# A change to a kernel

A Trainium2 kernel in Tile for eight cores. Each change is traced through the code before it is run; then its result is given, and at the end why.

## The inputs

From the reference program:

~~~python
D_MODEL = 1024
BATCH = 1
SEQ = 256
DEPTH = 2
CTX_LEN = 256
GRID_W = 64
N_MIXERS = 4
ALPHA = (2 * DEPTH) ** 0.25
BETA = (8 * DEPTH) ** -0.25
LN_EPS = 1e-5
ATT_HEADS = 8
ATT_HEAD_DIM = D_MODEL // (2 * ATT_HEADS)
ROPE_THETA = 10000.0
Q_BLOCK = 128
POOL_WINDOWS = (2, 4, 8, 16)
POOL_GROUP = D_MODEL // len(POOL_WINDOWS)
FFT_GROUPS = 4
FFT_GROUP = D_MODEL // FFT_GROUPS
HY_BANDS = 16
HY_EMB = 2 * HY_BANDS + 1
HY_FILTER_HIDDEN = 64
HY_TARGET = 1e-2
HY_FAST = 0.3
HY_SLOW = 1.5
N_EXPERTS = 16
N_GROUPS = 4
EXPERTS_PER_GROUP = N_EXPERTS // N_GROUPS
TOP_K = 2
D_EXPERT = 1024
MOE_BLOCK = 256
kernel_name = "hybrid_diffusion_interleaved_moe_trunk"
~~~

The reference program's inputs, by name, type and shape, before any split over the cores:

~~~text
x: bfloat16 [1, 256, 1024]
c: bfloat16 [1, 1024]
ctx: bfloat16 [1, 256, 1024]
c_ctx: bfloat16 [1024]
mod_w: bfloat16 [2, 1024, 6144]
mod_b: bfloat16 [2, 6144]
ln_g: bfloat16 [2, 2, 1024]
ln_b: bfloat16 [2, 2, 1024]
attn_wqkv: bfloat16 [1, 1024, 3072]
attn_wo: bfloat16 [1, 1024, 1024]
attn_lam: bfloat16 [1, 4, 64]
attn_subln: bfloat16 [1, 128]
pool_w: bfloat16 [1, 4, 256, 256]
pool_scale: bfloat16 [1, 1024]
fnet_w: bfloat16 [0, 1024, 1024]
fnet_b: bfloat16 [0, 1024]
hy_win: bfloat16 [0, 1024, 3072]
hy_bin: bfloat16 [0, 3072]
hy_conv_w: bfloat16 [0, 3, 3072]
hy_conv_b: bfloat16 [0, 3072]
hy_f1: bfloat16 [0, 33, 64]
hy_fb1: bfloat16 [0, 64]
hy_f2: bfloat16 [0, 64, 64]
hy_fb2: bfloat16 [0, 64]
hy_f3: bfloat16 [0, 64, 2048]
hy_freq: bfloat16 [0, 64]
hy_skip: bfloat16 [0, 1024]
hy_wo: bfloat16 [0, 1024, 1024]
hy_bo: bfloat16 [0, 1024]
router_w: bfloat16 [1024, 16]
router_b: bfloat16 [16]
moe_wg: bfloat16 [2, 16, 1024, 1024]
moe_wu: bfloat16 [2, 16, 1024, 1024]
moe_wd: bfloat16 [2, 16, 1024, 1024]
~~~

## The kernel

This version passes the check below.

~~~python
import math
import numpy as np
import ml_dtypes
from concourse import mybir
import concourse.bass as bass
S8 = ("core_a", "core_b", "hbm")
GROUPS = [list(range(8))]
BF = mybir.dt.bfloat16
F32 = mybir.dt.float32
ALU = mybir.AluOpType
ACTF = mybir.ActivationFunctionType
AX = mybir.AxisListType
C = 128
ALPHA = 4 ** 0.25
EPS = 1e-5
LAM_INIT = 0.8 - 0.6 * math.exp(0.0)
def input_shard_spec():
    return {
        "c": (None, S8),
        "c_ctx": (S8,),
        "mod_w": (None, S8, None),
        "attn_wo": (None, S8, None),
        "moe_wg": (None, S8, None, None),
        "moe_wu": (None, S8, None, None),
        "moe_wd": (None, S8, None, None),
    }
def _tables():
    bf = ml_dtypes.bfloat16
    t = np.arange(256)
    half = 32
    inv = 10000.0 ** (-np.arange(0, half, 2, dtype=np.float32) / half)
    ar = (t // 64).astype(np.float32)[:, None] * inv
    ac = (t % 64).astype(np.float32)[:, None] * inv
    ang = np.concatenate([ar, ar, ac, ac], axis=-1)
    cos = np.cos(ang).T
    sin = np.sin(ang).T
    rope = np.concatenate([np.tile(cos, (2, 1)), np.tile(sin, (2, 1))], axis=1)
    perm = np.zeros((128, 128), np.float32)
    for m in range(128):
        b = m % 32
        if b < 16:
            perm[m + 16, m] = -1.0
        else:
            perm[m - 16, m] = 1.0
    ident = np.eye(128, dtype=np.float32)
    tri = (np.arange(128)[:, None] < np.arange(128)[None, :])
    p = np.arange(128)
    tok = [32 * (p // 16) + 16 * i + p % 16 for i in range(2)]
    order = lambda a, b: a < b
    iota = np.tile(np.arange(128, dtype=np.float32), (128, 1))
    consts = np.concatenate([ident, perm, tri.astype(np.float32), iota, rope], axis=1)
    pool = np.zeros((8, 128, 2, 4, 32), np.float32)
    for g, win in enumerate((2, 4, 8, 16)):
        A = np.zeros((256, 256), np.float64)
        for q in range(256):
            lo = min(max(q - win // 2, 0), 256)
            hi = min(max(q - win // 2 + win, 0), 256)
            A[q, lo:hi] += 1.0 / (hi - lo)
            A[q, q] -= 1.0
        for s in range(8):
            for i in range(2):
                pool[s, :, i, g, :] = A[32 * s:32 * s + 32][:, tok[i]].T
    return consts.astype(bf), pool.reshape(8, 128, 256).astype(bf)
def kernel(tc, ins, outs):
    nc = tc.nc
    consts_np, pool_np = _tables()
    consts_d = nc.inline_tensor(consts_np, name="k_consts")
    pool_d = nc.inline_tensor(pool_np, name="k_pool")
    pid = nc.sync.partition_id()
    V, A, G, PE, SP = nc.vector, nc.scalar, nc.gpsimd, nc.tensor, nc.sync
    def exchange(dst, src, **kw):
        with tc.collective(replica_groups=GROUPS, shared_outs=[dst], sems=1) as cc:
            (recv,) = cc.sems
            cc.remote_dma_broadcast_einops(dst, src, remote_sem=recv, **kw)
            cc.wait_inc(recv, 16, acquire=[dst])
    with tc.sbuf_pool(name="sb", bufs=1) as sb, tc.sbuf_pool(name="wp", bufs=32) as wp, tc.psum_pool(name="pp", bufs=8) as pp:
        ea_cm = tc.sbuf_pool(name="ea", bufs=1)
        ea = ea_cm.__enter__()
        cnt = [0]
        def bank(dt=F32):
            cnt[0] += 1
            return pp.tile([128, 512 if dt == F32 else 1024], dt, tag="b", name=f"bk{cnt[0]}")
        pools = [sb]
        def T(shape, dt, name):
            return pools[-1].tile(shape, dt, name=name)
        cT = T([128, 2], BF, "cT")
        A.dma_start(out=cT[:, 0:1], in_=ins["c"].rearrange("o p -> p o"))
        A.dma_start(out=cT[:, 1:2], in_=ins["c_ctx"].rearrange("(p o) -> p o", o=1))
        def load_mod(l, q):
            w = wp.tile([128, 2048], BF, tag="w", name=f"mw{l}{q}")
            SP.dma_start(out=w[:], in_=ins["mod_w"][l][:, 2048 * q:2048 * q + 2048])
            return w
        modw = [[load_mod(0, 0)], []]
        mslice = lambda l, j: modw[l][j // 16][:, 128 * (j % 16):128 * (j % 16) + 128]
        xr = wp.tile([128, 2, 1024], BF, tag="w", name="xr")
        cr = wp.tile([128, 2, 1024], BF, tag="w", name="cr")
        kc = T([128, 1024], BF, "kc")
        A.dma_start(out=kc[:], in_=consts_d[:, :])
        SP.dma_start(out=xr[:], in_=ins["x"][0].rearrange("(i p) d -> p i d", p=128))
        SP.dma_start(out=cr[:], in_=ins["ctx"][0].rearrange("(i p) d -> p i d", p=128))
        rowsA = ea.tile([128, 128], BF, name="rowsA")
        rowsB = ea.tile([41, 128], BF, name="rowsB")
        A.dma_start(out=rowsA[0:96], in_=ins["mod_b"].rearrange("l (s d) -> (l s) d", d=128))
        A.dma_start(out=rowsA[96:128], in_=ins["ln_g"].rearrange("l j (k d) -> (l j k) d", d=128))
        A.dma_start(out=rowsB[0:32], in_=ins["ln_b"].rearrange("l j (k d) -> (l j k) d", d=128))
        A.dma_start(out=rowsB[32:40], in_=ins["pool_scale"].rearrange("o (k d) -> (o k) d", d=128))
        A.dma_start(out=rowsB[40:41], in_=ins["attn_subln"][:, :])
        wqkv = ea.tile([128, 8, 3, 128], BF, name="wqkv")
        for s in range(3):
            SP.dma_start(
                out=wqkv[:, :, s, :],
                in_=ins["attn_wqkv"][0][:, bass.ds(pid * 128 + s * 1024, 128)].rearrange("(k p) f -> p k f", p=128),
            )
        xown = ea.tile([32, 1024], BF, name="xown")
        SP.dma_start(out=xown[:], in_=ins["x"][0][bass.ds(pid * 32, 32), :])
        poolA = T([128, 2, 4, 32], BF, "poolA")
        SP.dma_start(out=poolA[:].rearrange("p a b c -> p (a b c)"), in_=pool_d[bass.ds(pid, 1)].rearrange("o p f -> (o p) f"))
        lamb = ea.tile([128, 256], BF, name="lamb")
        A.dma_start(out=lamb[:], in_=ins["attn_lam"].rearrange("o a b -> o (a b)").broadcast_to([128, 256]))
        rwb = T([128, 8, 16], BF, "rwb")
        A.dma_start(out=rwb[:], in_=ins["router_w"].rearrange("(k p) e -> p k e", p=128))
        rbb = T([1, 16], BF, "rbb")
        A.dma_start(out=rbb[:], in_=ins["router_b"].rearrange("(o e) -> o e", o=1))
        modw[0] += [load_mod(0, 1), load_mod(0, 2)]
        wo = T([128, 1024], BF, "wo")
        SP.dma_start(out=wo[:], in_=ins["attn_wo"][0])
        def load_experts(l):
            res = []
            for e in range(2):
                mats = []
                for m in ("moe_wg", "moe_wu", "moe_wd"):
                    src = ins[m][l, e].rearrange("(k p) f -> p k f", p=128)
                    ch = []
                    for q in range(4):
                        w = wp.tile([128, 2, 1024], BF, tag="w", name=f"w{l}{e}{m}{q}")
                        SP.dma_start(out=w[:], in_=src[:, 2 * q:2 * q + 2, :])
                        ch.append(w)
                    mats.append(ch)
                res.append(mats)
            return res
        W0 = load_experts(0)
        ident = kc[:, 0:128]
        permT = kc[:, 128:256]
        tri = kc[:, 256:384]
        iota = kc[:, 384:512]
        cosT = kc[:, 512:768]
        sinT = kc[:, 768:1024]
        ones = T([128, 128], BF, "ones")
        V.memset(ones[:], 1.0)
        onesD = T([128, 128], BF, "onesD")
        V.memset(onesD[:], 1.0 / 1024)
        mhalf = T([128, 32], F32, "mhalf")
        V.memset(mhalf[:], -0.5)
        ones1 = T([1, 32], F32, "ones1")
        V.memset(ones1[:], 1.0)
        th = T([128, 2], F32, "th")
        A.activation(out=th[:], in_=cT[:], func=ACTF.Tanh, scale=0.5)
        s1 = T([128, 2], F32, "s1")
        V.scalar_tensor_tensor(out=s1[:], in0=th[:], scalar=1.0, in1=cT[:], op0=ALU.add, op1=ALU.mult)
        sc = T([128, 2], BF, "sc")
        V.tensor_scalar(out=sc[:], in0=s1[:], scalar1=0.5, scalar2=None, op0=ALU.mult)
        b = bank()
        for j in range(16):
            PE.matmul(b[:, 2 * j:2 * j + 2], mslice(0, j), sc[:], start=True, stop=True)
        mA = T([128, 32], F32, "mA")
        V.tensor_copy(mA[:], b[:, 0:32])
        mAall = T([128, 8, 32], F32, "mAall")
        exchange(mAall[:], mA[:], repeat="R p f -> S p R f")
        mAs = T([128, 16, 2], F32, "mAs")
        V.tensor_reduce(out=mAs[:].rearrange("p a b -> p (a b)"), in_=mAall[:].rearrange("p r f -> p f r"), axis=AX.X, op=ALU.add)
        constT = T([128, 169], F32, "constT")
        b = bank(BF)
        PE.transpose(b[:, 0:128], rowsA[:], ident)
        PE.transpose(b[:, 128:169], rowsB[:], ident[0:41, 0:41])
        V.tensor_copy(constT[:], b[:, 0:169])
        modb = lambda l: constT[:, l * 48:l * 48 + 48]
        lng = lambda l, j: constT[:, 96 + (l * 2 + j) * 8:96 + (l * 2 + j) * 8 + 8]
        lnb = lambda l, j: constT[:, 128 + (l * 2 + j) * 8:128 + (l * 2 + j) * 8 + 8]
        psc = constT[:, 160:168]
        subln = T([128, 1], F32, "subln")
        V.tensor_scalar(out=subln[:], in0=constT[:, 168:169], scalar1=1.0 - LAM_INIT, scalar2=None, op0=ALU.mult)
        mod1 = T([128, 2, 16], F32, "mod1")
        for v in range(2):
            V.tensor_add(mod1[:, v], mAs[:, :, v], modb(0)[:, 0:16])
            V.tensor_scalar(out=mod1[:, v, 8:16], in0=mod1[:, v, 8:16], scalar1=1.0, scalar2=None, op0=ALU.add)
        xT = ea.tile([128, 8, 512], BF, name="xT")
        for k2 in range(4):
            b = bank(BF)
            for kk in range(2):
                k = 2 * k2 + kk
                for i in range(2):
                    PE.transpose(b[:, kk * 512 + i * 128:kk * 512 + i * 128 + 128], xr[:, i, k * 128:k * 128 + 128], ident)
                    PE.transpose(b[:, kk * 512 + 256 + i * 128:kk * 512 + 256 + i * 128 + 128], cr[:, i, k * 128:k * 128 + 128], ident)
            eng = V.tensor_copy if k2 % 2 == 0 else A.copy
            eng(xT[:, 2 * k2:2 * k2 + 2, :], b[:].rearrange("p (a f) -> p a f", a=2))
        hT = ea.tile([128, 8, 512], BF, name="hT")
        for k in range(8):
            V.tensor_scalar(out=hT[:, k, 0:256], in0=xT[:, k, 0:256], scalar1=mod1[:, 0, 8 + k:9 + k], scalar2=mod1[:, 0, k:k + 1], op0=ALU.mult, op1=ALU.add)
            A.activation(out=hT[:, k, 256:512], in_=xT[:, k, 256:512], func=ACTF.Identity, scale=mod1[:, 1, 8 + k:9 + k], bias=mod1[:, 1, k:k + 1])
        b = bank(BF)
        for k in range(8):
            PE.transpose(b[:, 32 * k:32 * k + 32], xown[:, 128 * k:128 * k + 128], ident[0:32, 0:32])
        xa = T([128, 256], F32, "xa0")
        V.tensor_scalar(out=xa[:], in0=b[:, 0:256], scalar1=ALPHA, scalar2=None, op0=ALU.mult)
        lp = ea.tile([128, 2, 64], F32, name="lp")
        lv = lamb[:].rearrange("p (a b d) -> p a b d", a=2, b=2)
        V.tensor_mul(lp[:], lv[:, :, 0, :], lv[:, :, 1, :])
        ls = T([128, 2], F32, "ls")
        V.tensor_reduce(out=ls[:], in_=lp[:], axis=AX.X, op=ALU.add)
        le = T([128, 2], F32, "le")
        A.activation(out=le[:], in_=ls[:], func=ACTF.Exp)
        nlam = T([128, 1], F32, "nlam")
        V.tensor_sub(nlam[:], le[:, 1:2], le[:, 0:1])
        V.tensor_scalar(out=nlam[:], in0=nlam[:], scalar1=-LAM_INIT, scalar2=None, op0=ALU.add)
        bq = bank()
        bk = bank()
        for k in range(8):
            PE.matmul(bq[:, 0:256], wqkv[:, k, 0, :], hT[:, k, 0:256], start=(k == 0), stop=(k == 7))
        for k in range(8):
            PE.matmul(bk[:], wqkv[:, k, 1, :], hT[:, k, :], start=(k == 0), stop=(k == 7))
        qk = ea.tile([128, 512], BF, name="qk")
        A.copy(qk[:, 0:256], bq[:, 0:256])
        A.copy(qk[:, 256:512], bk[:, 0:256])
        kr = ea.tile([128, 512], BF, name="kr")
        qr = ea.tile([128, 256], BF, name="qr")
        A.copy(kr[:, 256:512], bk[:, 256:512])
        br = bank()
        PE.matmul(br[:, 0:256], permT, qk[:, 0:256], start=True, stop=True)
        PE.matmul(br[:, 256:512], permT, qk[:, 256:512], start=True, stop=True)
        t1 = ea.tile([128, 2, 256], F32, name="t1")
        t2 = ea.tile([128, 2, 256], F32, name="t2")
        V.tensor_mul(t1[:, 0], bq[:, 0:256], cosT)
        V.tensor_mul(t1[:, 1], bk[:, 0:256], cosT)
        V.tensor_mul(t2[:, 0], br[:, 0:256], sinT)
        V.tensor_mul(t2[:, 1], br[:, 256:512], sinT)
        G.tensor_add(qr[:], t1[:, 0], t2[:, 0])
        V.tensor_add(kr[:, 0:256], t1[:, 1], t2[:, 1])
        bv = bank()
        for kt in range(4):
            for k in range(8):
                PE.matmul(bv[:, 128 * kt:128 * kt + 128], hT[:, k, 128 * kt:128 * kt + 128], wqkv[:, k, 2, :], start=(k == 0), stop=(k == 7))
        vs = ea.tile([128, 512], BF, name="vs")
        A.copy(vs[:], bv[:])
        pr = ea.tile([128, 2, 2, 512], BF, name="pr")
        dg = ea.tile([128, 2, 2, 128], BF, name="dg")
        st = ea.tile([128, 4, 4], F32, name="st")
        for i in range(2):
            for n in range(2):
                u = 2 * i + n
                bs = bank()
                PE.matmul(bs[:], qr[64 * n:64 * n + 64, 128 * i:128 * i + 128], kr[64 * n:64 * n + 64, :], start=True, stop=True)
                V.reduce_max(out=st[:, u, 0:1], in_=bs[:], axis=AX.X)
                V.tensor_scalar(out=st[:, u, 1:2], in0=st[:, u, 0:1], scalar1=-0.125, scalar2=None, op0=ALU.mult)
                A.activation(out=pr[:, i, n], in_=bs[:], func=ACTF.Exp, scale=0.125, bias=st[:, u, 1:2], accum_out=st[:, u, 2:3])
                V.reciprocal(st[:, u, 3:4], st[:, u, 2:3])
                if n == 1:
                    V.tensor_mul(st[:, u, 3:4], st[:, u, 3:4], nlam[:])
                V.tensor_scalar(out=dg[:, i, n], in0=ident, scalar1=st[:, u, 3:4], scalar2=None, op0=ALU.mult)
        aT = ea.tile([128, 4, 256], BF, name="aT")
        for k2 in range(2):
            b = bank()
            for kk in range(2):
                kt = 2 * k2 + kk
                for i in range(2):
                    for n in range(2):
                        PE.matmul(b[:, kk * 256 + i * 128:kk * 256 + i * 128 + 128], pr[:, i, n, 128 * kt:128 * kt + 128], dg[:, i, n], start=(n == 0), stop=(n == 1))
            (V.tensor_copy if k2 == 0 else A.copy)(aT[:, 2 * k2:2 * k2 + 2, :], b[:].rearrange("p (a f) -> p a f", a=2))
        bo = bank()
        for i in range(2):
            for kt in range(4):
                PE.matmul(bo[:, 128 * i:128 * i + 128], aT[:, kt, 128 * i:128 * i + 128], vs[:, 128 * kt:128 * kt + 128], start=(kt == 0), stop=(kt == 3))
        osq = ea.tile([128, 128], F32, name="osq")
        rs = T([128, 2], F32, "rs")
        on = ea.tile([128, 2, 128], BF, name="on")
        for i in range(2):
            A.activation(out=osq[:], in_=bo[:, 128 * i:128 * i + 128], func=ACTF.Square, accum_out=rs[:, i:i + 1])
        rs2 = T([128, 2], F32, "rs2")
        V.tensor_scalar(out=rs2[:], in0=rs[:], scalar1=1.0 / 128, scalar2=EPS, op0=ALU.mult, op1=ALU.add)
        rs3 = T([128, 2], F32, "rs3")
        G.tensor_tensor(out=rs3[:], in0=rs2[:], in1=mhalf[:, 0:2], op=ALU.pow)
        b = bank(BF)
        for i in range(2):
            V.tensor_scalar(out=on[:, i], in0=bo[:, 128 * i:128 * i + 128], scalar1=rs3[:, i:i + 1], scalar2=None, op0=ALU.mult)
            PE.transpose(b[:, 128 * i:128 * i + 128], on[:, i], ident)
        oT = T([128, 256], BF, "oT")
        V.tensor_scalar(out=oT[:], in0=b[:, 0:256], scalar1=subln[:], scalar2=None, op0=ALU.mult)
        ea_cm.__exit__(None, None, None)
        la_cm = tc.tile_pool(name="la", bufs=1, reuse_waits="tile")
        la = la_cm.__enter__()
        mB = T([128, 80], F32, "mB")
        b = bank()
        for j in range(32):
            PE.matmul(b[:, j:j + 1], mslice(0, 16 + j), sc[:, 0:1], start=True, stop=True)
        V.tensor_copy(mB[:, 0:32], b[:, 0:32])
        mBall = T([128, 8, 32], F32, "mBall")
        exchange(mBall[:], mB[:, 0:32], repeat="R p f -> S p R f")
        M0 = T([128, 48], F32, "M0")
        V.tensor_reduce(out=M0[:, 16:48], in_=mBall[:].rearrange("p r f -> p f r"), axis=AX.X, op=ALU.add)
        V.tensor_add(M0[:, 16:48], M0[:, 16:48], modb(0)[:, 16:48])
        abuf = T([128, 8, 8, 32], BF, "abuf")
        arecv = T([128, 8, 256], BF, "arecv")
        def send_partial(banks):
            for q, bb in enumerate(banks):
                eng = V.tensor_copy if q % 2 == 0 else A.copy
                eng(abuf[:, :, 2 * q:2 * q + 2, :].rearrange("p s k t -> p k s t"), bb[:].rearrange("p (k s t) -> p k s t", k=2, s=8))
            exchange(arecv[:], abuf[:].rearrange("p s k t -> p s (k t)"), rearrange="R p S f -> S p R f")
            b = bank()
            for r in range(8):
                PE.matmul(b[:, 0:256], ident, arecv[:, r, :], start=(r == 0), stop=(r == 7))
            return b
        def bc(v):
            return v.unsqueeze(2).to_broadcast([128, 8, 32])
        def small(name, op):
            t = T([128, 8], F32, name)
            op(t[:])
            return t
        def r8(ap):
            return ap.rearrange("p (k t) -> p k t", k=8)
        lncnt = [0]
        def layer_norm(by, gate, xa_in):
            n = lncnt[0]
            lncnt[0] += 1
            yg = sb.tile([128, 256], F32, name=f"yg{n}", tag="yg")
            V.tensor_mul(r8(yg[:]), r8(by[:, 0:256]), bc(gate[:]))
            u = sb.tile([128, 256], F32, name=f"u{n}", tag="u")
            V.tensor_add(u[:], yg[:], xa_in[:])
            ub = sb.tile([128, 2, 256], BF, name=f"ub{n}", tag="ub")
            V.tensor_copy(ub[:, 0], u[:])
            A.activation(out=ub[:, 1], in_=u[:], func=ACTF.Square)
            b = bank()
            for k in range(8):
                PE.matmul(b[:, 0:64].rearrange("p (a t) -> p a t", a=2), onesD[:], ub[:, :, 32 * k:32 * k + 32], start=(k == 0), stop=(k == 7))
            mu = sb.tile([128, 64], F32, name=f"mu{n}", tag="mu")
            V.tensor_copy(mu[:], b[:, 0:64])
            var = sb.tile([128, 32], F32, name=f"var{n}", tag="var")
            V.tensor_mul(var[:], mu[:, 0:32], mu[:, 0:32])
            V.tensor_sub(var[:], mu[:, 32:64], var[:])
            V.tensor_scalar(out=var[:], in0=var[:], scalar1=0.0, scalar2=EPS, op0=ALU.max, op1=ALU.add)
            rstd = sb.tile([128, 32], F32, name=f"rstd{n}", tag="rstd")
            G.tensor_tensor(out=rstd[:], in0=var[:], in1=mhalf[:], op=ALU.pow)
            xc = sb.tile([128, 256], F32, name=f"xc{n}", tag="xc")
            bt = lambda ap: ap.unsqueeze(1).to_broadcast([128, 8, 32])
            V.tensor_sub(r8(xc[:]), r8(u[:]), bt(mu[:, 0:32]))
            xn = sb.tile([128, 256], F32, name=f"xn{n}", tag="xn")
            V.tensor_mul(r8(xn[:]), r8(xc[:]), bt(rstd[:]))
            return xn
        def affine(xn, g, b_, dt, name, eng=None):
            eng = eng or V
            t = sb.tile([128, 256], F32, name=name + "_t", tag="aff_t" + ("v" if eng is V else "g"))
            eng.tensor_mul(r8(t[:]), r8(xn[:]), bc(g))
            o = T([128, 256], dt, name)
            eng.tensor_add(r8(o[:]), r8(t[:]), bc(b_))
            return o
        def rows_allgather(hf, name):
            hb = la.tile([128, 256], BF, name=name + "_hb", tag="hb")
            A.copy(hb[:], hf[:])
            b = bank(BF)
            for k in range(8):
                PE.transpose(b[0:32, 128 * k:128 * k + 128], hb[:, 32 * k:32 * k + 32], ident)
            hr = la.tile([32, 1024], BF, name=name + "_hr", tag="hr")
            V.tensor_copy(hr[:, 0:512], b[0:32, 0:512])
            A.copy(hr[:, 512:1024], b[0:32, 512:1024])
            ha = la.tile([128, 2, 1024], BF, name=name + "_ha", tag="ha")
            exchange(ha[:], hr[:], repeat="R (i t) f -> S (R t) i f", sizes={"t": 16})
            return ha
        rwf = T([128, 8, 16], F32, "rwf")
        G.tensor_copy(rwf[:], rwb[:])
        rbf = T([1, 16], F32, "rbf")
        G.tensor_copy(rbf[:], rbb[:])
        def moe(l, h2, W):
            nm = f"m{l}"
            rt = lambda shape, dt, name: la.tile(shape, dt, name=nm + name, tag="mo_" + name)
            b = bank()
            for k in range(8):
                PE.matmul(b[0:32, 0:16], h2[:, 32 * k:32 * k + 32], rwf[:, k, :], start=(k == 0), stop=False)
            PE.matmul(b[0:32, 0:16], ones1[:], rbf[:], start=False, stop=True)
            ha = rows_allgather(h2, nm)
            mx = rt([32, 1], F32, "mx")
            V.reduce_max(out=mx[:], in_=b[0:32, 0:16], axis=AX.X, negate=True)
            ee = rt([32, 4, 4], F32, "ee")
            A.activation(out=ee[:].rearrange("p a b -> p (a b)"), in_=b[0:32, 0:16], func=ACTF.Exp, bias=mx[:])
            m1 = rt([32, 4], F32, "m1")
            V.tensor_reduce(out=m1[:], in_=ee[:], axis=AX.X, op=ALU.max)
            eq = rt([32, 4, 4], F32, "eq")
            b4 = lambda ap: ap.unsqueeze(2).to_broadcast([32, 4, 4])
            V.tensor_tensor(out=eq[:], in0=ee[:], in1=b4(m1[:]), op=ALU.is_lt)
            V.tensor_mul(eq[:], eq[:], ee[:])
            m2 = rt([32, 4], F32, "m2")
            V.tensor_reduce(out=m2[:], in_=eq[:], axis=AX.X, op=ALU.max)
            gs = rt([32, 4], F32, "gs")
            V.tensor_add(gs[:], m1[:], m2[:])
            gm = rt([32, 1], F32, "gm")
            V.reduce_max(out=gm[:], in_=gs[:], axis=AX.X)
            gsel = rt([32, 4], F32, "gsel")
            V.tensor_scalar(out=gsel[:], in0=gs[:], scalar1=gm[:], scalar2=None, op0=ALU.is_ge)
            gr = rt([32, 1], F32, "gr")
            V.reciprocal(gr[:], gm[:])
            V.tensor_scalar(out=gsel[:], in0=gsel[:], scalar1=gr[:], scalar2=None, op0=ALU.mult)
            V.tensor_tensor(out=eq[:], in0=ee[:], in1=b4(m2[:]), op=ALU.is_ge)
            V.tensor_mul(eq[:], eq[:], ee[:])
            wt = rt([32, 16], F32, "wt")
            V.tensor_mul(wt[:].rearrange("p (a b) -> p a b", a=4), eq[:], b4(gsel[:]))
            wr = rt([128, 2, 2], F32, "wr")
            exchange(wr[:], wt[:], rearrange="R (i t) (S e) -> S (R t) i e", sizes={"t": 16})
            mk = rt([128, 2, 2], BF, "mk")
            V.tensor_scalar(out=mk[:], in0=wr[:], scalar1=0.0, scalar2=None, op0=ALU.is_gt)
            wrb = rt([128, 2, 2], BF, "wrb")
            G.tensor_copy(wrb[:], wr[:])
            off = rt([128, 2, 2], F32, "off")
            V.tensor_scalar(out=off[:], in0=mk[:], scalar1=-1000.0, scalar2=1000.0, op0=ALU.mult, op1=ALU.add)
            bp = bank()
            PE.matmul(bp[:, 0:2], tri, mk[:, 0], start=True, stop=True)
            PE.matmul(bp[:, 2:4], ones[:], mk[:, 0], start=True, stop=False)
            PE.matmul(bp[:, 2:4], tri, mk[:, 1], start=False, stop=True)
            pos = rt([128, 4], F32, "pos")
            V.tensor_add(pos[:], bp[:, 0:4], off[:].rearrange("p a b -> p (a b)"))
            oh = rt([128, 2, 2, C], BF, "oh")
            for i in range(2):
                for e in range(2):
                    V.tensor_scalar(out=oh[:, i, e], in0=iota[:, 0:C], scalar1=pos[:, 2 * i + e:2 * i + e + 1], scalar2=None, op0=ALU.is_equal)
            xe = rt([128, 8, 2 * C], BF, "xe")
            for k2 in range(4):
                b = bank()
                for kk in range(2):
                    k = 2 * k2 + kk
                    for i in range(2):
                        PE.matmul(b[:, kk * 256:kk * 256 + 2 * C], ha[:, i, 128 * k:128 * k + 128], oh[:, i].rearrange("p e c -> p (e c)"), start=(i == 0), stop=(i == 1))
                (V.tensor_copy if k2 % 2 == 0 else A.copy)(xe[:, 2 * k2:2 * k2 + 2, :], b[:].rearrange("p (a f) -> p a f", a=2)[:, :, 0:2 * C])
            bw = bank()
            for e in range(2):
                for i in range(2):
                    PE.matmul(bw[0:C, e:e + 1], oh[:, i, e], wrb[:, i, e:e + 1], start=(i == 0), stop=(i == 1))
            ws = rt([C, 2], F32, "ws")
            V.tensor_scalar(out=ws[:], in0=bw[0:C, 0:2], scalar1=0.5, scalar2=None, op0=ALU.mult)
            bt = bank(BF)
            for e in range(2):
                for i in range(2):
                    PE.transpose(bt[0:C, (2 * e + i) * 128:(2 * e + i) * 128 + 128], oh[:, i, e], ident)
            ohT = rt([C, 2, 8, 2, 16], BF, "ohT")
            for e in range(2):
                V.tensor_copy(ohT[:, e].rearrange("p r i t -> p i r t"), bt[0:C, e * 256:e * 256 + 256].rearrange("p (i r t) -> p i r t", i=2, r=8))
            yes = []
            for e in range(2):
                wg, wu, wd = W[e]
                hx = la.tile([128, 8, C], BF, name=f"{nm}hx{e}", tag="mo_hx", bufs=2)
                for jh in range(2):
                    bg = bank()
                    bu = bank()
                    for w, bb in ((wg, bg), (wu, bu)):
                        for j in range(4):
                            fj = (jh * 4 + j) * 128
                            for k in range(8):
                                PE.matmul(bb[:, C * j:C * j + C], w[k // 2][:, k % 2, fj:fj + 128], xe[:, k, e * C:e * C + C], start=(k == 0), stop=(k == 7))
                    tt = la.tile([128, 4 * C], F32, name=f"{nm}tt{e}{jh}", tag="mo_tt")
                    A.activation(out=tt[:], in_=bg[:, 0:4 * C], func=ACTF.Tanh, scale=0.5)
                    V.scalar_tensor_tensor(out=tt[:], in0=tt[:], scalar=1.0, in1=bg[:, 0:4 * C], op0=ALU.add, op1=ALU.mult)
                    V.tensor_mul(hx[:, 4 * jh:4 * jh + 4, :].rearrange("p a c -> p (a c)"), tt[:], bu[:, 0:4 * C])
                ye = la.tile([C, 1024], BF, name=f"{nm}ye{e}", tag="mo_ye", bufs=2)
                by = [bank(), bank()]
                for h in range(2):
                    for j in range(8):
                        PE.matmul(by[h][0:C, :], hx[:, j, :], wd[j // 2][:, j % 2, 512 * h:512 * h + 512], start=(j == 0), stop=(j == 7))
                V.tensor_scalar(out=ye[:, 0:512], in0=by[0][0:C, :], scalar1=ws[:, e:e + 1], scalar2=None, op0=ALU.mult)
                A.activation(out=ye[:, 512:1024], in_=by[1][0:C, :], func=ACTF.Copy, scale=ws[:, e:e + 1])
                yes.append(ye)
            banks = []
            for k2 in range(4):
                b = bank()
                for kk in range(2):
                    k = 2 * k2 + kk
                    for e in range(2):
                        PE.matmul(b[:, 256 * kk:256 * kk + 256], yes[e][:, 128 * k:128 * k + 128], ohT[:, e].rearrange("p r i t -> p (r i t)"), start=(e == 0), stop=(e == 1))
                banks.append(b)
            return send_partial(banks)
        banks = []
        for k2 in range(4):
            b = bank()
            for kk in range(2):
                k = 2 * k2 + kk
                PE.matmul(b[:, 256 * kk:256 * kk + 256], wo[:, 128 * k:128 * k + 128], oT[:], start=True, stop=True)
            banks.append(b)
        by = send_partial(banks)
        def coef(l, j, M, seg_sh, seg_sc, nm):
            s = small(nm + "s", lambda o: G.tensor_scalar(out=o, in0=M[:, 8 * seg_sc:8 * seg_sc + 8], scalar1=1.0, scalar2=None, op0=ALU.add))
            a = small(nm + "a", lambda o: G.tensor_mul(o, lng(l, j), s[:]))
            t = small(nm + "t", lambda o: G.tensor_mul(o, lnb(l, j), s[:]))
            bb = small(nm + "b", lambda o: G.tensor_add(o, t[:], M[:, 8 * seg_sh:8 * seg_sh + 8]))
            return a, bb
        def coefres(l, j, nm):
            a = small(nm + "ra", lambda o: G.tensor_scalar(out=o, in0=lng(l, j), scalar1=ALPHA, scalar2=None, op0=ALU.mult))
            bb = small(nm + "rb", lambda o: G.tensor_scalar(out=o, in0=lnb(l, j), scalar1=ALPHA, scalar2=None, op0=ALU.mult))
            return a, bb
        def gate1(M, seg, nm):
            return small(nm, lambda o: G.tensor_scalar(out=o, in0=M[:, 8 * seg:8 * seg + 8], scalar1=1.0, scalar2=None, op0=ALU.add))
        g01 = gate1(M0, 2, "g01")
        a01, b01 = coef(0, 0, M0, 3, 4, "c01")
        ra01, rb01 = coefres(0, 0, "c01")
        xn = layer_norm(by, g01, xa)
        h2 = affine(xn, a01[:], b01[:], F32, "h2_0")
        xa = affine(xn, ra01[:], rb01[:], F32, "xa1", G)
        modw[1] = [load_mod(1, q) for q in range(3)]
        poolw = wp.tile([128, 4, 2, 256], BF, tag="w", name="poolw")
        SP.dma_start(out=poolw[:], in_=ins["pool_w"][0].rearrange("g (h p) e -> p g h e", p=128))
        by = moe(0, h2, W0)
        W1 = load_experts(1)
        b = bank()
        for j in range(48):
            PE.matmul(b[:, j:j + 1], mslice(1, j), sc[:, 0:1], start=True, stop=True)
        mC = T([128, 48], F32, "mC")
        V.tensor_copy(mC[:], b[:, 0:48])
        mCall = T([128, 8, 48], F32, "mCall")
        exchange(mCall[:], mC[:], repeat="R p f -> S p R f")
        M1 = T([128, 48], F32, "M1")
        V.tensor_reduce(out=M1[:], in_=mCall[:].rearrange("p r f -> p f r"), axis=AX.X, op=ALU.add)
        V.tensor_add(M1[:], M1[:], modb(1))
        g02 = gate1(M0, 5, "g02")
        a02, b02 = coef(0, 1, M1, 0, 1, "c02")
        ra02, rb02 = coefres(0, 1, "c02")
        xn = layer_norm(by, g02, xa)
        hl = affine(xn, a02[:], b02[:], F32, "hl")
        xa = affine(xn, ra02[:], rb02[:], F32, "xa2", G)
        ha = rows_allgather(hl, "pl")
        b = bank()
        for k in range(8):
            for i in range(2):
                PE.matmul(b[:, 32 * k:32 * k + 32], ha[:, i, 128 * k:128 * k + 128], poolA[:, i, k // 2, :], start=(i == 0), stop=(i == 1))
        pT = T([128, 8, 32], BF, "pT")
        V.tensor_copy(pT[:].rearrange("p k t -> p (k t)"), b[:, 0:256])
        by = bank()
        for g in range(4):
            for eh in range(2):
                for dh in range(2):
                    PE.matmul(by[:, 32 * (2 * g + eh):32 * (2 * g + eh) + 32], poolw[:, g, dh, 128 * eh:128 * eh + 128], pT[:, 2 * g + dh, :], start=(dh == 0), stop=(dh == 1))
        g11 = gate1(M1, 2, "g11")
        g11p = small("g11p", lambda o: G.tensor_mul(o, g11[:], psc))
        a11, b11 = coef(1, 0, M1, 3, 4, "c11")
        ra11, rb11 = coefres(1, 0, "c11")
        xn = layer_norm(by, g11p, xa)
        h2 = affine(xn, a11[:], b11[:], F32, "h2_1")
        xa = affine(xn, ra11[:], rb11[:], F32, "xa3", G)
        by = moe(1, h2, W1)
        g12 = gate1(M1, 5, "g12")
        xn = layer_norm(by, g12, xa)
        xo = affine(xn, lng(1, 1), lnb(1, 1), BF, "xo")
        b = bank(BF)
        for c4 in range(4):
            for h in range(2):
                PE.transpose(b[32 * c4:32 * c4 + 32, 128 * h:128 * h + 128], xo[:, 32 * (2 * c4 + h):32 * (2 * c4 + h) + 32], ident, tile_position=(0, 32 * c4))
        orow = T([128, 256], BF, "orow")
        V.tensor_copy(orow[:], b[:, 0:256])
        oall = la.tile([128, 8, 256], BF, name="oall")
        exchange(oall[:], orow[:], repeat="R p f -> S p R f")
        for c4 in range(4):
            (SP if c4 % 2 == 0 else A).dma_start(
                out=outs[0][0].rearrange("(r t) f -> t r f", t=32)[:, :, 256 * c4:256 * c4 + 256],
                in_=oall[32 * c4:32 * c4 + 32])
        la_cm.__exit__(None, None, None)
~~~

## The check

Each version is built for the chip and then run in the instruction-level simulator with its race detector on. The run must end, and the outputs must be finite and agree with the reference within bounds. A version can fail by a data race, a semaphore race, a deadlock, NaN or inf, wrong values, a read of memory that it has not written, or a refusal by the build. The simulator fills memory that was never written with NaN and refuses most reads of bytes that still belong to an earlier tile. Tile gives a tile its slot at its first write; tiles of one tag take their slots in the order in which the code first writes them, while other ready work may be reordered; a deadlock over slots is found when the kernel is built.

## Change 1, to the kernel above

~~~diff
--- before.py
+++ after.py
@@ -11,6 +11,7 @@
 ACTF = mybir.ActivationFunctionType
 AX = mybir.AxisListType
 C = 128
+DEPTH = 3
 ALPHA = 4 ** 0.25
 EPS = 1e-5
 LAM_INIT = 0.8 - 0.6 * math.exp(0.0)
@@ -68,12 +69,15 @@
     pool_d = nc.inline_tensor(pool_np, name="k_pool")
     pid = nc.sync.partition_id()
     V, A, G, PE, SP = nc.vector, nc.scalar, nc.gpsimd, nc.tensor, nc.sync
+    cc_box = []
+    nsem = [0]
     def exchange(dst, src, **kw):
-        with tc.collective(replica_groups=GROUPS, shared_outs=[dst], sems=1) as cc:
-            (recv,) = cc.sems
-            cc.remote_dma_broadcast_einops(dst, src, remote_sem=recv, **kw)
-            cc.wait_inc(recv, 16, acquire=[dst])
-    with tc.sbuf_pool(name="sb", bufs=1) as sb, tc.sbuf_pool(name="wp", bufs=32) as wp, tc.psum_pool(name="pp", bufs=8) as pp:
+        cc = cc_box[0]
+        recv = cc.sems[nsem[0]]
+        nsem[0] += 1
+        cc.remote_dma_broadcast_einops(dst, src, remote_sem=recv, **kw)
+        cc.wait_inc(recv, 16, acquire=[dst])
+    with tc.sbuf_pool(name="sb", bufs=1) as sb, tc.sbuf_pool(name="wp", bufs=29) as wp, tc.psum_pool(name="pp", bufs=8) as pp:
         ea_cm = tc.sbuf_pool(name="ea", bufs=1)
         ea = ea_cm.__enter__()
         cnt = [0]
@@ -83,12 +87,28 @@
         pools = [sb]
         def T(shape, dt, name):
             return pools[-1].tile(shape, dt, name=name)
+        mAall = T([128, 8, 32], F32, "mAall")
+        mBall = T([128, 8, 32], F32, "mBall")
+        mCall = T([128, 8, 48], F32, "mCall")
+        arecv = T([128, 8, 256], BF, "arecv")
+        has = [T([128, 2, 1024], BF, f"ha{q}") for q in range(2)]
+        wrs = [T([128, 2, 2], F32, f"wr{l}") for l in range(2)]
+        oall = T([128, 8, 256], BF, "oall")
+        cc_cm = tc.collective(replica_groups=GROUPS, shared_outs=[mAall[:], mBall[:], mCall[:], arecv[:], has[0][:], has[1][:], wrs[0][:], wrs[1][:], oall[:]], sems=12)
+        cc_box.append(cc_cm.__enter__())
         cT = T([128, 2], BF, "cT")
         A.dma_start(out=cT[:, 0:1], in_=ins["c"].rearrange("o p -> p o"))
         A.dma_start(out=cT[:, 1:2], in_=ins["c_ctx"].rearrange("(p o) -> p o", o=1))
+        bulk = []
+        def bulk_dma(out, in_):
+            d = SP.dma_start(out=out, in_=in_)
+            if len(bulk) >= DEPTH:
+                tc.add_manual_dep(d.ins, bulk[-DEPTH].ins.name, mybir.DependencyInfo(mybir.DependencyClass.Sync, mybir.DependencyReason.DATA), reason="bounded DMA queue")
+            bulk.append(d)
         def load_mod(l, q):
             w = wp.tile([128, 2048], BF, tag="w", name=f"mw{l}{q}")
-            SP.dma_start(out=w[:], in_=ins["mod_w"][l][:, 2048 * q:2048 * q + 2048])
+            for h in range(2):
+                bulk_dma(w[:, 1024 * h:1024 * h + 1024], ins["mod_w"][l][:, 2048 * q + 1024 * h:2048 * q + 1024 * h + 1024])
             return w
         modw = [[load_mod(0, 0)], []]
         mslice = lambda l, j: modw[l][j // 16][:, 128 * (j % 16):128 * (j % 16) + 128]
@@ -133,7 +153,8 @@
                     ch = []
                     for q in range(4):
                         w = wp.tile([128, 2, 1024], BF, tag="w", name=f"w{l}{e}{m}{q}")
-                        SP.dma_start(out=w[:], in_=src[:, 2 * q:2 * q + 2, :])
+                        for h in range(2):
+                            bulk_dma(w[:, h, :], src[:, 2 * q + h, :])
                         ch.append(w)
                     mats.append(ch)
                 res.append(mats)
@@ -164,7 +185,6 @@
             PE.matmul(b[:, 2 * j:2 * j + 2], mslice(0, j), sc[:], start=True, stop=True)
         mA = T([128, 32], F32, "mA")
         V.tensor_copy(mA[:], b[:, 0:32])
-        mAall = T([128, 8, 32], F32, "mAall")
         exchange(mAall[:], mA[:], repeat="R p f -> S p R f")
         mAs = T([128, 16, 2], F32, "mAs")
         V.tensor_reduce(out=mAs[:].rearrange("p a b -> p (a b)"), in_=mAall[:].rearrange("p r f -> p f r"), axis=AX.X, op=ALU.add)
@@ -292,13 +312,11 @@
         for j in range(32):
             PE.matmul(b[:, j:j + 1], mslice(0, 16 + j), sc[:, 0:1], start=True, stop=True)
         V.tensor_copy(mB[:, 0:32], b[:, 0:32])
-        mBall = T([128, 8, 32], F32, "mBall")
         exchange(mBall[:], mB[:, 0:32], repeat="R p f -> S p R f")
         M0 = T([128, 48], F32, "M0")
         V.tensor_reduce(out=M0[:, 16:48], in_=mBall[:].rearrange("p r f -> p f r"), axis=AX.X, op=ALU.add)
         V.tensor_add(M0[:, 16:48], M0[:, 16:48], modb(0)[:, 16:48])
         abuf = T([128, 8, 8, 32], BF, "abuf")
-        arecv = T([128, 8, 256], BF, "arecv")
         def send_partial(banks):
             for q, bb in enumerate(banks):
                 eng = V.tensor_copy if q % 2 == 0 else A.copy
@@ -351,7 +369,7 @@
             o = T([128, 256], dt, name)
             eng.tensor_add(r8(o[:]), r8(t[:]), bc(b_))
             return o
-        def rows_allgather(hf, name):
+        def rows_allgather(hf, name, ha):
             hb = la.tile([128, 256], BF, name=name + "_hb", tag="hb")
             A.copy(hb[:], hf[:])
             b = bank(BF)
@@ -360,7 +378,6 @@
             hr = la.tile([32, 1024], BF, name=name + "_hr", tag="hr")
             V.tensor_copy(hr[:, 0:512], b[0:32, 0:512])
             A.copy(hr[:, 512:1024], b[0:32, 512:1024])
-            ha = la.tile([128, 2, 1024], BF, name=name + "_ha", tag="ha")
             exchange(ha[:], hr[:], repeat="R (i t) f -> S (R t) i f", sizes={"t": 16})
             return ha
         rwf = T([128, 8, 16], F32, "rwf")
@@ -374,7 +391,7 @@
             for k in range(8):
                 PE.matmul(b[0:32, 0:16], h2[:, 32 * k:32 * k + 32], rwf[:, k, :], start=(k == 0), stop=False)
             PE.matmul(b[0:32, 0:16], ones1[:], rbf[:], start=False, stop=True)
-            ha = rows_allgather(h2, nm)
+            ha = rows_allgather(h2, nm, has[0])
             mx = rt([32, 1], F32, "mx")
             V.reduce_max(out=mx[:], in_=b[0:32, 0:16], axis=AX.X, negate=True)
             ee = rt([32, 4, 4], F32, "ee")
@@ -400,7 +417,7 @@
             V.tensor_mul(eq[:], eq[:], ee[:])
             wt = rt([32, 16], F32, "wt")
             V.tensor_mul(wt[:].rearrange("p (a b) -> p a b", a=4), eq[:], b4(gsel[:]))
-            wr = rt([128, 2, 2], F32, "wr")
+            wr = wrs[l]
             exchange(wr[:], wt[:], rearrange="R (i t) (S e) -> S (R t) i e", sizes={"t": 16})
             mk = rt([128, 2, 2], BF, "mk")
             V.tensor_scalar(out=mk[:], in0=wr[:], scalar1=0.0, scalar2=None, op0=ALU.is_gt)
@@ -500,7 +517,7 @@
         xa = affine(xn, ra01[:], rb01[:], F32, "xa1", G)
         modw[1] = [load_mod(1, q) for q in range(3)]
         poolw = wp.tile([128, 4, 2, 256], BF, tag="w", name="poolw")
-        SP.dma_start(out=poolw[:], in_=ins["pool_w"][0].rearrange("g (h p) e -> p g h e", p=128))
+        bulk_dma(poolw[:], ins["pool_w"][0].rearrange("g (h p) e -> p g h e", p=128))
         by = moe(0, h2, W0)
         W1 = load_experts(1)
         b = bank()
@@ -508,7 +525,6 @@
             PE.matmul(b[:, j:j + 1], mslice(1, j), sc[:, 0:1], start=True, stop=True)
         mC = T([128, 48], F32, "mC")
         V.tensor_copy(mC[:], b[:, 0:48])
-        mCall = T([128, 8, 48], F32, "mCall")
         exchange(mCall[:], mC[:], repeat="R p f -> S p R f")
         M1 = T([128, 48], F32, "M1")
         V.tensor_reduce(out=M1[:], in_=mCall[:].rearrange("p r f -> p f r"), axis=AX.X, op=ALU.add)
@@ -519,7 +535,7 @@
         xn = layer_norm(by, g02, xa)
         hl = affine(xn, a02[:], b02[:], F32, "hl")
         xa = affine(xn, ra02[:], rb02[:], F32, "xa2", G)
-        ha = rows_allgather(hl, "pl")
+        ha = rows_allgather(hl, "pl", has[1])
         b = bank()
         for k in range(8):
             for i in range(2):
@@ -548,10 +564,10 @@
                 PE.transpose(b[32 * c4:32 * c4 + 32, 128 * h:128 * h + 128], xo[:, 32 * (2 * c4 + h):32 * (2 * c4 + h) + 32], ident, tile_position=(0, 32 * c4))
         orow = T([128, 256], BF, "orow")
         V.tensor_copy(orow[:], b[:, 0:256])
-        oall = la.tile([128, 8, 256], BF, name="oall")
         exchange(oall[:], orow[:], repeat="R p f -> S p R f")
         for c4 in range(4):
             (SP if c4 % 2 == 0 else A).dma_start(
                 out=outs[0][0].rearrange("(r t) f -> t r f", t=32)[:, :, 256 * c4:256 * c4 + 256],
                 in_=oall[32 * c4:32 * c4 + 32])
+        cc_cm.__exit__(None, None, None)
         la_cm.__exit__(None, None, None)
~~~

### Trace

1. Hunks in order.
- `DEPTH = 3`: a module constant.
- `exchange`: no collective of its own; it takes `cc_box[0]` and `cc.sems[nsem[0]]`. Pool `wp` goes from 32 to 29 slots.
- `mAall`, `mBall`, `mCall`, `arecv`, `has[0..1]`, `wrs[0..1]` and `oall` are made at the start in `sb`. One collective with `sems=12` is entered.
- `bulk_dma`: a manual edge to the DMA three back. `load_mod` uses two halves.
- `load_experts`: two DMAs per tile.
- The later tile creations of these nine buffers are removed; `rows_allgather` takes `ha`.
- `poolw` goes through `bulk_dma`. `cc_cm.__exit__` comes after the output DMAs.

2. Do 12 semaphores suffice? The calls of `exchange` are: mA, mB, the `wo` partial, moe 0 rows, moe 0 `wr`, moe 0 partial, mC, pool rows, moe 1 rows, moe 1 `wr`, moe 1 partial, `orow`. That is 12, with indices 0 to 11. `nsem[0]` runs while the one program is traced, so every core pairs the same index with the same exchange. Each semaphore carries one `wait_inc(recv, 16, ...)`, so no second round's increment can satisfy a first round's wait. Closed by `nsem[0] += 1`.

3. Names and shapes. `mAall`, `mBall`, `mCall` keep their shapes. `has[q]` is `[128, 2, 1024]` BF and `wrs[l]` is `[128, 2, 2]` F32, as the removed tiles were. `oall` keeps `[128, 8, 256]`. `wr = wrs[l]` and the `ha` argument give the later reads their names. First bytes come from the remote writes, and `acquire=[dst]` precedes each read. `la_cm.__exit__` still follows the reads of `oall`. `T` is defined before the nine tiles are made, and `cc_box` is filled before the first `exchange`.

4. Does one handshake leave reused destinations unprotected? Formerly each exchange opened its own collective over `dst`. Now `arecv` is written three times and `has[0]` twice under one entry. Can core R write round 2 of `arecv` while core S still reads round 1?
- S reads round 1 with eight matmuls `PE.matmul(b[:, 0:256], ident, arecv[:, r, :], ...)`. `layer_norm` reads that bank, then `h2_0`, `hb`, `hr`, then S's send into `has[0]`.
- R's round 2 send copies banks made from `yes`, from `xe`, from `ha`, which R reads only after its full count of 16, S's share included.
- So S's reads precede S's send, which precedes R's wait, which precedes R's round 2. PE completes its matmuls in order, as the Trainium skill says of TensorE.
Round 1 to 2 is ordered.

5. `arecv` round 2 to 3: S's moe 0 sum feeds `layer_norm`, `hl` and S's send into `has[1]`. R's round 3 needs `h2_1`, made from `by` of the pool matmuls, which read all of `has[1]`. Ordered likewise.
`has[0]`, moe 0 to moe 1: S reads it in the `xe` matmuls. All eight k of `xe` feed `bg` and `bu`, then `ye`, then S's moe 0 partial send. R needs that partial for `hl`, the pool and `h2_1` before it sends moe 1 rows. Ordered. The middle gather uses `has[1]`, so it does not even meet `has[0]`.

6. Are reused sources safe if a send is still reading them? `abuf` is rewritten for moe 0 only from banks that need `ha` from every core. Each core sent that `ha` after its wait on the first partial, which includes this core's data. A rewrite therefore follows the landing of the earlier send at every peer. `hr` (tag `hr`, one slot) is rewritten for the pool gather after the moe 0 partial arrived from all cores; those partials need `has[0]` filled. `wt` for moe 1 follows the same chain. `mA`, `mB`, `mC` and `orow` are sent once. No local completion guarantee has to be assumed.

7. Are the destinations clean at the start? The nine tiles are the first of `sb`, at one buffer each with distinct names, and they never share a slot with another tile. `oall` and `has` formerly lay in `la`, over bytes of `ea`; now they cannot meet `ea` data.

8. Space. The move adds 8192 (`has`) + 4096 (`oall`) + 64 (`wrs`, padded) = 12352 B to `sb`; `wp` loses 3 × 4096 = 12288 B. Net +64 B while `ea` is open, so the whole is added up.
- `sb`: the nine tiles 1024 + 1024 + 1536 + 4096 + 8192 + 64 + 4096 = 20032. `cT` through `oT`: 8640. `mB`, `M0`, `abuf`: 4608. Layer norm and affine scratch: 7680. Six F32 affine outputs and `xo`: 6656. `rwf`, `rbf`: 576. 23 small tiles: 736. `mC`, `M1`, `pT`, `orow`: 1408. Sum 50336.
- `wp`: 29 × 4096 = 118784.
- `ea`: 256 + 256 + 6144 + 2048 + 512 + 8192 + 8192 + 512 + 1024 + 1024 + 512 + 2048 + 2048 + 1024 + 4096 + 1024 + 64 + 2048 + 512 + 512 = 42048.
Total 211168 B, against about 208 KiB = 212992 B usable by the Trainium skill's SBUF page. It fits by about 1,700 B. The `la` phase holds about 20 KiB in place of `ea` and is smaller.

9. `wp` with 29 slots. First writes: mw00, xr, cr, mw01, mw02, then 24 of W0: exactly 29, so none waits. Then mw10, mw11, mw12 and `poolw` need four slots. mw00 is free after the 16 mA matmuls, xr and cr after the `xT` transposes, mw01 and mw02 after the 32 mB matmuls; five in all, none of which needs moe 0. The first W1 tile can take the fifth, and the other 23 follow W0 releases by moe 0. At the end 3 + 1 + 24 = 28 tiles are held, below 29. Does moe 0 need any later load? Of the `wp` tiles it reads W0 only. No cycle.

10. `bulk_dma`. At the fourth call `len(bulk)` is 3 and `bulk[-3]` is entry 0; call 5 takes entry 1; the last call takes the one three before it. The append comes after the lookup, so no DMA names itself. The edge runs from the new instruction to an earlier name, the direction the `issue_after` wording also uses. A later bulk load may wait on a W1 load that waits on a W0 release; every edge points back in program order, so this closes no cycle with step 9.

11. The split loads. `w[:, 1024 * h:1024 * h + 1024]` is fed from `2048 * q + 1024 * h`: for q = 2, h = 1, columns 5120 to 6143, the end of 6144. `w[:, h, :]` is fed from `src[:, 2 * q + h, :]`, with k = 7 at q = 3, h = 1. All halves are written; a matmul on either half depends on the DMA that wrote it. Destinations stay 128 partitions in dim 0.

12. What remains open: whether a collective may enclose ordinary compute and the `ea`/`la` switch. Its definition is not printed, and the Trainium skill does not say; no printed line forbids it.

13. Weighing: no fault follows from the lines. The riskiest new access is the remote rewrite of `arecv` without a fresh handshake; the moe row gather, which each core sends after reading the earlier round and which every sender waits for, closes it. A pass is forecast, with the remaining doubt in the long collective scope and the tight space.

Verdict before the run: it passes the check (chance of passing: 76 in 100).

### Result

The version passed the check.

## Why change 1 passed

A near version failed with a data race:

~~~text
concourse.bass_interp.WorkerRaceCondition: Worker process crashed during simulation: 1 (exit code 1), 2 (exit code 1), 3 (exit code 1), 4 (exit code 1), 5 (exit code 1), 6 (exit code 1), 7 (exit code 1), 8 (exit code 1)
Worker 1 raised bass_rust.RaceCondition: Multi-core race on ha_112: prior op issued by core 0, current op issued by core 6 (detected on core 0)
WRITE(ha_112) without proper synchronization with prior op READ(ha_112) which is core 0 PE instruction #1220, but this WRITE is only synchronized with core 0 PE instructions through #1219.
[cut]
~~~

From that version to this one:

~~~diff
--- before.py
+++ after.py
@@ -78,5 +78,5 @@
         cc.remote_dma_broadcast_einops(dst, src, remote_sem=recv, **kw)
         cc.wait_inc(recv, 16, acquire=[dst])
-    with tc.sbuf_pool(name="sb", bufs=1) as sb, tc.sbuf_pool(name="wp", bufs=30) as wp, tc.psum_pool(name="pp", bufs=8) as pp:
+    with tc.sbuf_pool(name="sb", bufs=1) as sb, tc.sbuf_pool(name="wp", bufs=29) as wp, tc.psum_pool(name="pp", bufs=8) as pp:
         ea_cm = tc.sbuf_pool(name="ea", bufs=1)
         ea = ea_cm.__enter__()
@@ -92,8 +92,8 @@
         mCall = T([128, 8, 48], F32, "mCall")
         arecv = T([128, 8, 256], BF, "arecv")
-        ha = T([128, 2, 1024], BF, "ha")
+        has = [T([128, 2, 1024], BF, f"ha{q}") for q in range(2)]
         wrs = [T([128, 2, 2], F32, f"wr{l}") for l in range(2)]
         oall = T([128, 8, 256], BF, "oall")
-        cc_cm = tc.collective(replica_groups=GROUPS, shared_outs=[mAall[:], mBall[:], mCall[:], arecv[:], ha[:], wrs[0][:], wrs[1][:], oall[:]], sems=12)
+        cc_cm = tc.collective(replica_groups=GROUPS, shared_outs=[mAall[:], mBall[:], mCall[:], arecv[:], has[0][:], has[1][:], wrs[0][:], wrs[1][:], oall[:]], sems=12)
         cc_box.append(cc_cm.__enter__())
         cT = T([128, 2], BF, "cT")
@@ -370,5 +370,5 @@
             eng.tensor_add(r8(o[:]), r8(t[:]), bc(b_))
             return o
-        def rows_allgather(hf, name):
+        def rows_allgather(hf, name, ha):
             hb = la.tile([128, 256], BF, name=name + "_hb", tag="hb")
             A.copy(hb[:], hf[:])
@@ -392,5 +392,5 @@
                 PE.matmul(b[0:32, 0:16], h2[:, 32 * k:32 * k + 32], rwf[:, k, :], start=(k == 0), stop=False)
             PE.matmul(b[0:32, 0:16], ones1[:], rbf[:], start=False, stop=True)
-            ha = rows_allgather(h2, nm)
+            ha = rows_allgather(h2, nm, has[0])
             mx = rt([32, 1], F32, "mx")
             V.reduce_max(out=mx[:], in_=b[0:32, 0:16], axis=AX.X, negate=True)
@@ -536,5 +536,5 @@
         hl = affine(xn, a02[:], b02[:], F32, "hl")
         xa = affine(xn, ra02[:], rb02[:], F32, "xa2", G)
-        ha = rows_allgather(hl, "pl")
+        ha = rows_allgather(hl, "pl", has[1])
         b = bank()
         for k in range(8):
~~~

The easiest place to break is the row gathers, now under one long collective. The pool gather is the only one whose reads are followed by no send from the reading core before the next gather. A peer's moe 1 rows need its own pool result, and so every core's pool send, but each core sends before it reads. Hence a peer can send moe 1 rows while another core still reads the pool rows.

`has = [T([128, 2, 1024], BF, f"ha{q}") for q in range(2)]` with `rows_allgather(hl, "pl", has[1])` keeps this right. Moe 1 writes `has[0]`, last read by moe 0's `xe` matmuls; each core's moe 0 partial follows those reads, and every peer waits for it in `arecv` before `hl`. Settled fact: `wait_inc` delays this core's later accesses to `dst`, so it cannot tell a peer that reading has ended.

The near version used one `ha` for all three gathers. Its message has core 6 writing `ha_112` while core 0's PE read #1220 is unordered, with order only through #1219. Of that buffer's two rewrites, the pool gather's is ordered by the moe 0 partial, which every sender waits for before `hl`, so the pair is the pool read and the moe 1 write. In the unchanged kernel `ha` also had one slot (tag `ha`), but each exchange entered its own `tc.collective`, which likely supplied the handshake.

On a chip. No chip run of this version is shown, and a pass in the simulator leaves that open.

The trace in hindsight. Step 5 decided it: moe 0's partial orders the reads of `has[0]` before the moe 1 write. Step 13 ranked `arecv` as riskiest, while the near version broke at the gather buffer.

Step 6 is false in "No local completion guarantee has to be assumed". `hr` has one slot and three writes. The third, for moe 1, follows no message proving that peers received the pool rows, so it rests on the local send having finished reading `hr`. The code printed does not show how Tile holds that.

Recounts of 12 semaphores, 29 slots and 211168 B agree. The pass settles, for the checker, the doubt in step 12 about a collective spanning compute and the `ea`/`la` switch.

To carry over. When several exchanges are put under one collective, check for each reused destination that every core sends something after its last read which all writers wait for before the next write; where no such send follows the last read, as after the pool gather, add one or let the next write go to another buffer.
